# A change to a kernel

A Trainium2 kernel in Tile for eight cores. Each change is traced through the code before it is run; then its result is given, and at the end why.

## The inputs

From the reference program:

~~~python
D_MODEL = 2048
BATCH = 1
SEQ = 256
DEPTH = 1
DN_HEAD_DIM = 128
DN_HEADS = (D_MODEL // 2) // DN_HEAD_DIM
DN_WIDTH = DN_HEADS * DN_HEAD_DIM
CONV_WIDTH = 4
CHUNK = 64
POOL_WINDOWS = (2, 4, 8, 16)
POOL_GROUPS = len(POOL_WINDOWS)
POOL_WIDTH = D_MODEL - DN_WIDTH
POOL_GROUP_DIM = POOL_WIDTH // POOL_GROUPS
MIX_WIDTH = DN_WIDTH + POOL_WIDTH
IN_COLS = 4 * DN_WIDTH + 2 * DN_HEADS + POOL_WIDTH
N_EXPERTS = 16
N_GROUPS = 4
EXPERTS_PER_GROUP = N_EXPERTS // N_GROUPS
TOP_K = 2
D_EXPERT = 1024
DISPATCH_BLOCK = 128
PLE_DIM = 256
ALPHA = (2.0 * DEPTH) ** 0.25
BETA_INIT = (8.0 * DEPTH) ** -0.25
LN_EPS = 1e-5
RMS_EPS = 1e-6
kernel_name = "hybrid_deltanet_pool_groupmoe_deepnorm"
_drawn_inputs = setup_float32
def setup_float32(seed: int = 0) -> dict:
    key = jax.random.key(0)
    ks = jax.random.split(key, 24)
    f32 = jnp.float32
    nrm = lambda k, shape: jax.random.normal(k, shape, f32)
    dt = jnp.exp(jax.random.uniform(ks[5], (DEPTH, DN_HEADS), f32, math.log(1e-3), math.log(1e-1)))
    return {
        "x": nrm(ks[0], (BATCH, SEQ, D_MODEL)),
        "p": nrm(ks[1], (DEPTH, BATCH, SEQ, PLE_DIM)),
        "w_in": nrm(ks[2], (DEPTH, D_MODEL, IN_COLS)) * D_MODEL ** -0.5,
        "conv_w": nrm(ks[3], (DEPTH, CONV_WIDTH, 3 * DN_WIDTH)) * CONV_WIDTH ** -0.5,
        "a_log": jnp.log(jax.random.uniform(ks[4], (DEPTH, DN_HEADS), f32, 1.0, 16.0)),
        "dt_bias": dt + jnp.log(-jnp.expm1(-dt)),
        "dn_norm_w": 1.0 + 0.02 * nrm(ks[6], (DEPTH, DN_HEAD_DIM)),
        "pool_w": nrm(ks[7], (DEPTH, POOL_GROUPS, POOL_GROUP_DIM, POOL_GROUP_DIM)) * POOL_GROUP_DIM ** -0.5,
        "pool_scale": 1.0 + 0.1 * nrm(ks[8], (DEPTH, POOL_WIDTH)),
        "w_out": nrm(ks[9], (DEPTH, MIX_WIDTH, D_MODEL)) * (MIX_WIDTH ** -0.5 * BETA_INIT),
        "ln1_g": 1.0 + 0.02 * nrm(ks[10], (DEPTH, D_MODEL)),
        "ln1_b": 0.02 * nrm(ks[11], (DEPTH, D_MODEL)),
        "w_router": nrm(ks[12], (D_MODEL, N_EXPERTS)) * D_MODEL ** -0.5,
        "b_router": 0.01 * nrm(ks[13], (N_EXPERTS,)),
        "w_e_gate": nrm(ks[14], (DEPTH, N_EXPERTS, D_MODEL, D_EXPERT)) * D_MODEL ** -0.5,
        "w_e_up": nrm(ks[15], (DEPTH, N_EXPERTS, D_MODEL, D_EXPERT)) * D_MODEL ** -0.5,
        "w_e_down": nrm(ks[16], (DEPTH, N_EXPERTS, D_EXPERT, D_MODEL)) * (D_EXPERT ** -0.5 * BETA_INIT),
        "ln2_g": 1.0 + 0.02 * nrm(ks[17], (DEPTH, D_MODEL)),
        "ln2_b": 0.02 * nrm(ks[18], (DEPTH, D_MODEL)),
        "w_ple_proj": nrm(ks[19], (DEPTH, PLE_DIM, D_MODEL)) * (PLE_DIM ** -0.5 * BETA_INIT),
        "w_ple_gate": nrm(ks[20], (DEPTH, D_MODEL, D_MODEL)) * D_MODEL ** -0.5,
    }
def setup_float32(seed=0):
    import zlib
    import numpy as np
    out = dict(_drawn_inputs(seed))
    spreads = {}
    factors = {'dn_norm_w': 3.555, 'ln2_g': 2.948, 'ln2_b': 2.963}
    for name, (base, spread) in spreads.items():
        noise = np.random.default_rng([zlib.crc32(name.encode()), seed]).standard_normal(out[name].shape)
        drawn = base * np.exp(spread * noise) if base else spread * noise
        out[name] = __import__('jax').numpy.asarray(drawn.astype(out[name].dtype))
    for name, factor in factors.items():
        out[name] = (out[name] * factor).astype(out[name].dtype)
    return out
def setup_inputs():
    return {k: jnp.asarray(v).astype(jnp.bfloat16) for k, v in setup_float32(0).items()}
~~~

## The kernel

This version passes the check below. Parts that the changes do not touch are left out, as marked.

~~~python
import math
import ml_dtypes
import numpy as np
import concourse.bass as bass
import concourse.tile as tile
from concourse import mybir
from concourse.kernels.custom_comms.mesh import tile_mesh_allgather_device
BF = mybir.dt.bfloat16
F32 = mybir.dt.float32
F16 = mybir.dt.float16
I32 = mybir.dt.int32
ALU = mybir.AluOpType
ACT = mybir.ActivationFunctionType
AX = mybir.AxisListType
GROUP = [list(range(8))]
ALPHA = 2.0 ** 0.25
CORES = ("core_a", "core_b", "hbm")
WIN = 64
RING = 14
DEPTH = 4
DBG = None
def input_shard_spec():
# ... lines 23 to 55 left out
def kernel(tc, ins, outs):
# ... lines 57 to 61 left out
    SYNC = mybir.DependencyInfo(mybir.DependencyClass.Sync, mybir.DependencyReason.DATA)
    chain = []
    def wload(o, i):
        ins_ = nc.sync.dma_start(out=o, in_=i)
        if len(chain) >= DEPTH:
            tc.add_manual_dep(ins_.ins, chain[-DEPTH].ins.name, SYNC, reason="limit queued loads")
        chain.append(ins_)
        return ins_
    def dbg(name, ap):
        if DBG is not None:
            DBG(nc, name, ap)
    V, S, G, T = nc.vector, nc.scalar, nc.gpsimd, nc.tensor
    streams = iter(range(100))
    def allgather(o, i, pat):
        tile_mesh_allgather_device(tc, o, i, pat, replica_groups=GROUP, stream=next(streams))
    cpool_cm = tc.sbuf_pool(name="const", bufs=1)
    wpool_cm = tc.sbuf_pool(name="gu", bufs=1)
    ppool_cm = tc.psum_pool(name="psum", bufs=1)
    with cpool_cm as cp, wpool_cm as wp, ppool_cm as pp:
        def psum(name, shape=(128, 512), dt=F32):
            return pp.tile(list(shape), dt, name=name, tag="ps", bufs=4)
        def ctile(shape, dt, name, tag=None):
            return cp.tile(list(shape), dt, name=name, tag=tag or name)
        apool_cm = tc.sbuf_pool(name="pa", bufs=1)
        with apool_cm as ap_:
            def at(shape, dt, name, tag=None, bufs=1):
                return ap_.tile(list(shape), dt, name=name, tag=tag or name, bufs=bufs)
            ms_cm = tc.manual_schedule(engines={mybir.EngineType.PE})
            ms_cm.__enter__()
            wz = ctile([128, 512], BF, "wz")
            V.memset(wz[:], 0.0)
            S.preload_act_table_set("natural_log_exp_and_others")
            x = ctile([128, 2, 2048], BF, "x", "x8")
            xv = ins["x"][0].rearrange("(h p) d -> p h d", p=128)
            cb = ctile([128, 8, 128], BF, "cb")
            nc.scalar.dma_start(out=cb[:, 0:2].rearrange("p a b -> p (a b)"), in_=cb_d[:, 0:256])
            for q in range(4):
# ... lines 99 to 105 left out
            def load_head(t):
                for q in range(2):
                    wload(wq4[t][:, 8 * q:8 * q + 8], w_in[:, 8 * q:8 * q + 8, bass.ds(pid * 128 + t * 1024, 128)])
# ... lines 109 to 145 left out
            V.tensor_scalar(out=mneg[:], in0=uincl, scalar1=-1.0, scalar2=1e30, op0=ALU.add, op1=ALU.mult)
            eps6 = ctile([128, 4], F32, "eps6")
            V.memset(eps6[:, 0:1], 1e-6)
            V.memset(eps6[:, 1:2], math.log(128.0 ** -0.5))
            V.memset(eps6[:, 2:3], 1e-5)
            gu_ps = []
            for i in range(4):
                t_ = pp.tile([128, 2, 256], F32, name=f"gu_ps{i}")
                gu_ps.append(t_)
            wos = [at([128, 8, 256], BF, f"wo{w}", tag=f"wq{w}") for w in range(2)]
            wov = ins["w_out"][0].rearrange("(w r p) c -> p w r c", w=2, p=128)
            wload(wos[1][:], wov[:, 1])
            wload(wos[0][:], wov[:, 0])
            xs_ = at([128, 2, 256], BF, "xs_")
            wload(xs_[:], xv[:, :, bass.ds(pid * 256, 256)])
            lnrows = at([8, 4, 256], BF, "lnrows")
            for k, nm in enumerate(("ln1_g", "ln1_b", "ln2_g", "ln2_b")):
                nc.gpsimd.dma_start(out=lnrows[:, k, :], in_=ins[nm][0].rearrange("(r c) -> r c", r=8))
            wr = at([128, 16, 16], BF, "wr")
            nc.gpsimd.dma_start(out=wr[:], in_=ins["w_router"].rearrange("(p j) e -> p j e", j=16))
            ln1p = at([128, 2, 16], BF, "ln1p")
            nc.gpsimd.dma_start(out=ln1p[:, 0], in_=ins["ln1_g"][0].rearrange("(p j) -> p j", j=16))
            nc.gpsimd.dma_start(out=ln1p[:, 1], in_=ins["ln1_b"][0].rearrange("(p j) -> p j", j=16))
            wrs = at([128, 2, 16], BF, "wrs")
            nc.gpsimd.dma_start(out=wrs[:], in_=ins["w_router"][bass.ds(pid * 256, 256), :].rearrange("(k p) e -> p k e", p=128))
            brb = at([128, 16], BF, "brb")
            nc.gpsimd.dma_start(out=brb[:], in_=ins["b_router"].rearrange("(a e) -> a e", a=1).to_broadcast([128, 16]))
            g1s = at([128, 2], BF, "g1s")
            nc.gpsimd.dma_start(out=g1s[:], in_=ins["ln1_g"][0, bass.ds(pid * 256, 256)].rearrange("(k p) -> p k", p=128))
            g2s = at([128, 2], BF, "g2s")
            nc.gpsimd.dma_start(out=g2s[:], in_=ins["ln2_g"][0, bass.ds(pid * 256, 256)].rearrange("(k p) -> p k", p=128))
            lnsl = ctile([128, 4, 256], BF, "lnsl")
            for k, nm in enumerate(("ln1_g", "ln1_b", "ln2_g", "ln2_b")):
                nc.gpsimd.dma_start(out=lnsl[:, k, :], in_=ins[nm][:, bass.ds(pid * 256, 256)].to_broadcast([128, 256]))
            pb_ = at([128, 2, 256], BF, "pb_")
            wload(pb_[:], ins["p"][0, 0].rearrange("(h p) k -> p h k", p=128))
            wpp = at([128, 2, 256], BF, "wpp")
            wload(wpp[:], ins["w_ple_proj"][0].rearrange("(k p) c -> p k c", p=128))
            guw = []
            def load_gu(e):
                t_ = wp.tile([128, 2, 16, 128], BF, name=f"guw{e}", tag="guw", bufs=RING)
                for k, nm in enumerate(("w_e_gate", "w_e_up")):
                    for q in range(2):
                        wload(t_[:, k, 8 * q:8 * q + 8].rearrange("p (j t) c -> p j t c", t=2),
                              ins[nm][0, e].rearrange("(j p t) c -> p j t c", j=8, t=2)[:, 4 * q:4 * q + 4])
                guw.append(t_)
            for e in range(RING):
                load_gu(e)
            def warm(n, bank=2):
                for i in range(n):
                    T.matmul(gu_ps[(bank + i) % 4 if n == 8 else bank][:].rearrange("p a b -> p (a b)"), lhsT=wz[:, 0:128], rhs=wz[:], start=True, stop=True)
            warm(8, 0)
            xT = at([128, 8, 2, 256], BF, "xT")
            for j in range(8):
                pt = psum("xt_ps", (128, 2, 2, 128), BF)
                for t in range(2):
                    for h in range(2):
                        T.transpose(pt[:, t, h, :], x[:, h, j * 256 + t * 128:j * 256 + (t + 1) * 128], ident)
                (V.tensor_copy if j % 2 == 0 else S.copy)(out=xT[:, j].rearrange("p t n -> p (t n)"), in_=pt[:].rearrange("p t h n -> p (t h n)"))
            pcw = psum("pcw", (128, 3, 4), BF)
            for t in range(3):
                T.transpose(pcw[:, t, :], cw4[:, t, :], ident[0:4, 0:4])
            cwT = at([128, 12], F32, "cwT")
            V.tensor_copy(out=cwT[:], in_=pcw[:].rearrange("p a b -> p (a b)"))
# ... lines 210 to 216 left out
            PJ = [gu_ps[3][:, 0], gu_ps[0][:, 0], gu_ps[1][:, 0], gu_ps[0][:, 1]]
            PU = [gu_ps[2][:, 0], gu_ps[3][:, 1]]
            def projmm(t, c):
                mm(PJ[t], wq4[t][:, c, :], xT[:, c // 2, c % 2, :], c == 0, c == 15)
            def sigmoid(i, nm, shape=(128, 256)):
                s_ = at(list(shape), F32, nm)
                S.activation(out=s_[:], in_=i, func=ACT.Exp, scale=-1.0)
                S.activation(out=s_[:], in_=s_[:], func=ACT.Ln, bias=1.0)
                S.activation(out=s_[:], in_=s_[:], func=ACT.Exp, scale=-1.0)
                return s_
            CV = {}
            def conv(t):
                y = at([128, 256], F32, f"cv{t}")
                S.mul(out=y[:], in_=PJ[t], mul=cwT[:, 4 * t + 3:4 * t + 4])
                for d in (1, 2, 3):
                    V.scalar_tensor_tensor(out=y[:, d:256], in0=PJ[t][:, 0:256 - d], scalar=cwT[:, 4 * t + 3 - d:4 * t + 4 - d], in1=y[:, d:256], op0=ALU.mult, op1=ALU.add)
                CV[t] = (y, sigmoid(y[:], f"sg{t}"))
            def l2a(t):
                conv(t)
                y, sg = CV[t]
                V.tensor_mul(out=y[:], in0=y[:], in1=sg[:])
                sq = at([128, 256], BF, f"sq{t}")
                V.tensor_mul(out=sq[:], in0=y[:], in1=y[:])
                CV[t] = (y, sg, sq)
            def l2b(t, o):
                y, sg, sq = CV[t]
                pss = psum("pss", (128, 256))
                mm(pss[:], ones_b[:], sq[:], True, True)
                S.activation(out=sg[:], in_=pss[:], func=ACT.Ln, bias=eps6[:, 0:1])
                if t == 0:
                    S.activation(out=sg[:], in_=sg[:], func=ACT.Exp, scale=-0.5, bias=eps6[:, 1:2])
                else:
                    S.activation(out=sg[:], in_=sg[:], func=ACT.Exp, scale=-0.5)
                V.tensor_mul(out=o, in0=y[:], in1=sg[:])
# ... lines 251 to 262 left out
            F = []
            def fill(n):
                for _ in range(min(n, len(F))):
                    F.pop(0)()
            def f_v():
                conv(2)
                V.tensor_mul(out=vT[:], in0=CV[2][0][:], in1=CV[2][1][:])
            def f_q():
                l2b(0, qT)
                V.tensor_mul(out=qd1[:], in0=qT[:, 128:256], in1=egB[:])
            def f_aq():
                paq = psum("paq", (128, 2, 128))
                for h in range(2):
                    mm(paq[:, h], kT[:, h * 128:(h + 1) * 128], qT[:, h * 128:(h + 1) * 128], True, True)
                V.tensor_mul(out=aq[:], in0=paq[:], in1=dec[:])
            def umm(h, c):
                mm(PU[h], xT[:, c // 2, c % 2, h * 128:(h + 1) * 128], wu[:, c, :], c == 0, c == 15)
                if c == 15:
                    S.copy(out=u[:, h], in_=PU[h])
            def f_tk():
                ptk = psum("ptk", (128, 4, 128), F16)
                for h in range(2):
                    T.transpose(ptk[:, h], kT[:, h * 128:(h + 1) * 128], id16[:])
                    T.transpose(ptk[:, 2 + h], vT[:, h * 128:(h + 1) * 128], id16[:])
                V.tensor_scalar(out=kdec0[:], in0=ptk[:, 0], scalar1=dec[:, 0, 127:128], scalar2=None, op0=ALU.mult)
                V.tensor_copy(out=vt[:], in_=ptk[:, 2:4])
            def f_z():
                sgz = sigmoid(PJ[3], "sgz")
                V.scalar_tensor_tensor(out=zs[:], in0=PJ[3], scalar=nwf[:, 0:1], in1=sgz[:], op0=ALU.mult, op1=ALU.mult)
            def f_pd():
                pd = psum("pd", (128, 2, 256))
                for k in range(2):
                    mm(pd[:, k, :], u[:, 0, k * 128:(k + 1) * 128], mtab[:, 0, :], True, False)
                    mm(pd[:, k, 128:256], u[:, 1, k * 128:(k + 1) * 128], mtab[:, 1, 128:256], False, True)
                S.copy(out=dT[:], in_=pd[:])
            def f_yp():
                pyp = psum("pyp", (128, 256))
                for k in range(2):
                    mm(pyp[:], pw[:, k], dT[:, k], k == 0, k == 1)
                V.tensor_scalar(out=y1[:, 1], in0=pyp[:], scalar1=nwf[:, 1:2], scalar2=None, op0=ALU.mult)
                allgather(evp[:], y1[:, 1], "R p f -> S p R f")
            def later(f, *args):
                F.append(lambda: f(*args))
# ... lines 306 to 372 left out
            BT = at([128, 2, 128], BF, "BT")
            for h in range(2):
                V.scalar_tensor_tensor(out=BT[:, h], in0=pkk[:, h], scalar=beta[:, h:h + 1], in1=dec[:, h], op0=ALU.mult, op1=ALU.mult)
            def evac(h, o, i):
                if h == 0:
                    V.tensor_copy(out=o, in_=i)
                else:
                    S.copy(out=o, in_=i)
# ... lines 381 to 392 left out
            X, XT = [None, None], [None, None]
# ... lines 394 to 495 left out
            def mixT(w, ev, k):
                for R in range(8):
                    T.matmul(pmT[:, k], lhsT=wos[w][:, R, k * 128:(k + 1) * 128], rhs=ev[:, R, :], start=w == 1 and R == 0 and k == 0, stop=w == 0 and R == 7, skip_group_check=True)
            def mix(w, ev, h):
                for R in range(8):
                    T.matmul(pm[:, h], lhsT=ev[:, R, h * 128:(h + 1) * 128], rhs=wos[w][:, R, :], start=w == 1 and R == 0 and h == 0, stop=w == 0 and R == 7, skip_group_check=True)
# ... lines 502 to 549 left out
            with tc.issue_after(e2done.ins):
                plg = psum("plg", (128, 2, 2, 8), BF)
                for k in range(2):
                    for t in range(2):
                        T.transpose(plg[:, k, t, :], lnrows[:, k, t::2], ident[0:8, 0:8])
                gb1 = ctile([128, 2, 2, 8], F32, "gb1")
                V.tensor_copy(out=gb1[:], in_=plg[:])
                pl2 = psum("pl2", (128, 2, 2, 8), BF)
                for m in range(2):
                    for k in range(2):
                        T.transpose(pl2[:, m, k, :], lnrows[:, 2 + m, k * 128:(k + 1) * 128], ident[0:8, 0:8])
                gb2 = ctile([128, 2, 8, 2], BF, "gb2")
                V.tensor_copy(out=gb2[:].rearrange("p k r m -> p m k r"), in_=pl2[:])
                g2f = ctile([128, 2], F32, "g2f")
                V.tensor_copy(out=g2f[:], in_=g2s[:])
                ppT = psum("ppT", (128, 2, 2, 128), BF)
                for h in range(2):
                    for k in range(2):
                        T.transpose(ppT[:, k, h], pb_[:, h, k * 128:(k + 1) * 128], ident)
                pT = at([128, 2, 256], BF, "pT")
                S.copy(out=pT[:], in_=ppT[:].rearrange("p k h n -> p k (h n)"))
                hp = ctile([128, 2, 256], F32, "hp")
                for h in range(2):
                    ppp = psum("ppp", (128, 256))
                    for k in range(2):
                        mm(ppp[:], pT[:, k, h * 128:(h + 1) * 128], wpp[:, k], k == 0, k == 1)
                    S.mul(out=hp[:, h], in_=ppp[:], mul=0.5)
                hpb = ctile([128, 2, 256], F32, "hpb")
                io = ctile([128, 512], F16, "io")
                G.iota(io[:], [[1, 512]], base=0, channel_multiplier=0, allow_small_or_imprecise_dtypes=True)
                tm = ctile([128, 2, 16], F32, "tm")
                ti = ctile([128, 32], F32, "ti")
                G.iota(ti[:], [[0, 2], [1, 16]], base=0, channel_multiplier=0, allow_small_or_imprecise_dtypes=True)
                tiv = ti[:].rearrange("p (h e) -> p h e", h=2)
                V.tensor_scalar(out=tm[:], in0=tiv, scalar1=-(2.0 ** -21), scalar2=1.0, op0=ALU.mult, op1=ALU.add)
                pat = ctile([128, 32], F32, "pat")
                V.tensor_scalar(out=pat[:], in0=ti[:], scalar1=0.5, scalar2=None, op0=ALU.is_gt)
            warm(10, 3)
        bpool_cm = tc.sbuf_pool(name="pb", bufs=1, reuse_waits="tile")
        dpool_cm = tc.sbuf_pool(name="pdn", bufs=1, reuse_waits="tile")
        with dpool_cm as dp:
          hall = dp.tile([128, 9, 512], BF, name="hall")
          hidT = dp.tile([128, 768], BF, name="hidT")
          CwT = dp.tile([128, 4, 256], BF, name="CwT")
          ax1 = dp.tile([128, 2, 256], F32, name="ax1")
          axT = dp.tile([128, 2, 256], F32, name="axT")
          with bpool_cm as bp:
            def bt(shape, dt, name):
                return bp.tile(list(shape), dt, name=name)
# ... lines 599 to 677 left out
            mm(ppos[:, 2], ones_b[:], scn[:, 1], False, True)
            warm(5)
            pk = bt([128, 2, 2], F32, "pk")
            jk = bt([128, 2, 16], F32, "jk")
            P = bt([128, 2, 512], BF, "P")
            P1 = bt([128, 2, 512], BF, "P1")
            for h in range(2):
                for i, kk in enumerate((k1f, k2f)):
                    V.scalar_tensor_tensor(out=jk[:, h], in0=kk[:, h], scalar=1.0, in1=ppos[:, h], op0=ALU.mult, op1=ALU.mult, accum_out=pk[:, i, h:h + 1])
            for h in range(2):
                V.tensor_scalar(out=P1[:, h], in0=io[:], scalar1=pk[:, 0, h:h + 1], scalar2=None, op0=ALU.is_equal)
                lastP = V.scalar_tensor_tensor(out=P[:, h], in0=io[:], scalar=pk[:, 1, h:h + 1], in1=P1[:, h], op0=ALU.is_equal, op1=ALU.add)
            cnt = bt([128, 3, 16], I32, "cnt")
            with tc.issue_after(lastP.ins):
                V.tensor_copy(out=cnt[:, 0:2], in_=ppos[:, 2:4])
                V.tensor_reduce(out=cnt[:, 2, 0:8], in_=ppos[:, 3].rearrange("p (a b) -> p a b", b=2), axis=AX.X, op=ALU.max)
            xg = bt([128, 17 * 512], BF, "xg")
            V.memset(xg[:, 8192:8704], 0.0)
            xgv = xg[:, 0:8192].rearrange("p (r t n) -> p r t n", t=2, n=512)
            pxgs = {}
            def disp(i, h):
                R, t = i // 2, i % 2
                if h == 0:
                    pxgs[i] = psum("pxg")
                mm(pxgs[i][:], ns[h][R // 2][:, (R % 2) * 256 + t:(R % 2 + 1) * 256:2], P[:, h], h == 0, h == 1)
                if h == 0:
                    return
                if t == 0:
                    V.tensor_scalar(out=xgv[:, R, t, :], in0=pxgs[i][:], scalar1=gb1[:, 0, t, R:R + 1], scalar2=gb1[:, 1, t, R:R + 1], op0=ALU.mult, op1=ALU.add)
                else:
                    S.activation(out=xgv[:, R, t, :], in_=pxgs[i][:], func=ACT.Identity, scale=gb1[:, 0, t, R:R + 1], bias=gb1[:, 1, t, R:R + 1])
            for i in range(3):
# ... lines 710 to 715 left out
            tc.keep_in_program_order(S.preload_act_table_set("silu_and_others"))
            dbg("xg", xgv)
            _, st_pe = nc.values_load_multi_w_load_instructions(cnt[0:1, 0, :], [mybir.EngineType.PE], min_val=0, max_val=512, skip_runtime_bounds_check_because="an expert's first row is a sum of counts, at most 512")
            _, nn_pe = nc.values_load_multi_w_load_instructions(cnt[0:1, 2, 0:8], [mybir.EngineType.PE], min_val=0, max_val=256, skip_runtime_bounds_check_because="an expert has at most 256 tokens")
            _, st_v = nc.values_load_multi_w_load_instructions(cnt[0:1, 0, :], [mybir.EngineType.DVE], min_val=0, max_val=512, skip_runtime_bounds_check_because="an expert's first row is a sum of counts, at most 512")
            _, st_a = nc.values_load_multi_w_load_instructions(cnt[0:1, 0, :], [mybir.EngineType.Activation], min_val=0, max_val=512, skip_runtime_bounds_check_because="an expert's first row is a sum of counts, at most 512")
            gsem = tc.alloc_semaphore("gsem")
            xes = {}
            def window(e):
                xe = bp.tile([128, 2, 16, WIN], BF, name="xe", bufs=2)
                for q in range(2):
                    w_ = V.tensor_copy(out=xe[:, q], in_=xg[:, bass.ds(st_v[e + q], 8192)].rearrange("p (c n) -> p c n", n=512)[:, :, 0:WIN])
                    xes.setdefault("first", w_)
                xes[e] = xe
            window(0)
            firstx = xes["first"]
            with tc.issue_after(firstx.ins):
                V.memset(hall[:, 8, :], 0.0)
                for h in range(2):
                    V.tensor_tensor(out=hpb[:, h], in0=hp[:, h], in1=lnsl[:, 3], op=ALU.add)
            for e in range(0, 16, 2):
                for k in range(2):
                    if e + k >= RING:
                        load_gu(e + k)
                if e + 2 < 16:
                    window(e + 2)
                xe = xes[e]
                gus = [gu_ps[(e + q) % 4] for q in range(2)]
                with tc.tile_critical(done={(gsem, 1): [wz, *gus, guw[e], guw[e + 1], xe]}):
                    with T.If(nn_pe[e // 2] > WIN):
                        def over(c, first, lastc):
                            for q in range(2):
                                for k in range(2):
                                    if c is None:
                                        l_, r_ = wz[:, 0:128], wz[:, 0:256 - WIN]
                                    else:
                                        l_ = guw[e + q][:, k].rearrange("p c n -> p (c n)")[:, bass.ds(c * 128, 128)]
                                        r_ = xg[:, bass.ds(st_pe[e + q] + c * 512 + WIN, 256 - WIN)]
                                    mm(gus[q][:, k, WIN:256], l_, r_, first, lastc)
                        over(None, True, False)
                        with T.Fori(0, 16) as c:
                            over(c, False, False)
                        over(None, False, True)
                    for q in range(2):
                        for k in range(2):
                            for c in range(16):
                                last = mm(gus[q][:, k, 0:WIN], guw[e + q][:, k, c, :], xe[:, q, c, :], c == 0, c == 15)
                    last.then_inc(gsem, 1)
                for q in range(2):
                    h1 = bp.tile([128, 256], F32, name="h1", bufs=2)
                    S.activation(out=h1[:], in_=gus[q][:, 0], func=ACT.Silu)
                    V.tensor_tensor(out=hidT[:, bass.ds(st_v[e + q], 256)], in0=h1[:], in1=gus[q][:, 1], op=ALU.mult)
            with tc.issue_after(firstx.ins):
                wsum = bt([128, 2], F32, "wsum")
                wk = bt([128, 2, 2], F32, "wk")
                for i, kk in enumerate((k1f, k2f)):
                    V.tensor_tensor(out=jk[:], in0=kk, in1=ex[:], op=ALU.mult)
                    V.tensor_reduce(out=wk[:, i], in_=jk[:], axis=AX.X, op=ALU.add)
                V.tensor_tensor(out=wsum[:], in0=wk[:, 0], in1=wk[:, 1], op=ALU.add)
                V.reciprocal(out=wsum[:], in_=wsum[:])
                V.tensor_tensor(out=wk[:], in0=wk[:], in1=wsum[:].unsqueeze(1).to_broadcast([128, 2, 2]), op=ALU.mult)
                wd_ = bt([128, 2], F32, "wd_")
                V.tensor_tensor(out=wd_[:], in0=wk[:, 0], in1=wk[:, 1], op=ALU.subtract)
# ... lines 779 to 786 left out
                for h in range(2):
                    V.tensor_scalar(out=ax1[:, h], in0=r32[:, h], scalar1=rstd[:, h:h + 1], scalar2=nmr[:, h:h + 1], op0=ALU.mult, op1=ALU.add)
                    V.scalar_tensor_tensor(out=ax1[:, h], in0=ax1[:, h], scalar=ALPHA, in1=lnsl[:, 0], op0=ALU.mult, op1=ALU.mult)
                    V.scalar_tensor_tensor(out=ax1[:, h], in0=lnsl[:, 1], scalar=ALPHA, in1=ax1[:, h], op0=ALU.mult, op1=ALU.add)
                    pxt = psum("pxt", (128, 2, 128))
                    for k in range(2):
                        T.transpose(pxt[:, k], ax1[:, h, k * 128:(k + 1) * 128], identf[:])
                    V.tensor_copy(out=axT[:, :, h * 128:(h + 1) * 128], in_=pxt[:])
                for k in range(2):
                    V.tensor_scalar(out=axT[:, k], in0=axT[:, k], scalar1=g2f[:, k:k + 1], scalar2=None, op0=ALU.mult)
          epool_cm = tc.sbuf_pool(name="pe", bufs=1, reuse_waits="tile")
          with epool_cm as ep:
            def et(shape, dt, name):
                return ep.tile(list(shape), dt, name=name)
            wds = []
            for e in range(0, 16, 2):
                t_ = wp.tile([128, 2, 8, 256], BF, name=f"wd{e}", tag="guw", bufs=RING)
                for k in range(2):
                    for q in range(2):
                        wload(t_[:, k, 4 * q:4 * q + 4], ins["w_e_down"][0, e + k].rearrange("(r p) c -> p r c", p=128)[:, 4 * q:4 * q + 4])
                wds.append(t_)
            allgather(hall[:, 0:8, :], hidT[:, 0:512], "R p f -> S p R f")
            YT = [et([128, 768], BF, f"YT{k}") for k in range(2)]
            dsem = tc.alloc_semaphore("dsem")
            wg = wp.tile([128, 8, 2, 256], BF, name="wg", tag="guw", bufs=RING)
            wgv = ins["w_ple_gate"][0].rearrange("(r k p) c -> p r k c", r=8, k=2)
            wload(wg[:, 0:4], wgv[:, 0:4])
            wload(wg[:, 4:8], wgv[:, 4:8])
            warm(20)
            ms_cm.__exit__(None, None, None)
            ms2 = tc.manual_schedule(engines={mybir.EngineType.PE, mybir.EngineType.DVE, mybir.EngineType.Activation})
            ms2.__enter__()
            mh = et([128, 2], F32, "mh")
            V.memset(mh[:, 0:1], -0.5)
            V.memset(mh[:, 1:2], 0.5)
            hes = []
            hf = hall[:].rearrange("p r n -> p (r n)")
            def hwin(e):
                he = ep.tile([128, 2, 8, WIN], BF, name=f"he{e}")
                for q in range(2):
                    V.tensor_copy(out=he[:, q], in_=hf[:, bass.ds(st_v[e + q], 4096)].rearrange("p (r n) -> p r n", n=512)[:, :, 0:WIN])
                hes.append(he)
            hwin(0)
            hwin(2)
            for e in range(0, 16, 2):
                wdt = wds[e // 2]
                if e > 8:
                    for i in range(2):
                        T.matmul(gu_ps[e % 4][:].rearrange("p a b -> p (a b)"), lhsT=wz[:, 0:128], rhs=wz[:], start=True, stop=True)
                yps = [gu_ps[(e + q) % 4] for q in range(2)]
                if e + 4 < 16:
                    hwin(e + 4)
                he = hes[e // 2]
                with tc.tile_critical(done={(dsem, 1): [wz, *yps, wdt, he]}):
                    with T.If(nn_pe[e // 2] > WIN):
                        def over2(c, first, lastc):
                            for q in range(2):
                                for k in range(2):
                                    if c is None:
                                        l_, r_ = wz[:, 0:128], wz[:, 0:256 - WIN]
                                    else:
                                        l_ = wdt[:, q].rearrange("p r c -> p (r c)")[:, bass.ds(c * 256 + k * 128, 128)]
                                        r_ = hf[:, bass.ds(st_pe[e + q] + c * 512 + WIN, 256 - WIN)]
                                    mm(yps[q][:, k, WIN:256], l_, r_, first, lastc)
                        over2(None, True, False)
                        with T.Fori(0, 8) as c:
                            over2(c, False, False)
                        over2(None, False, True)
                    for q in range(2):
                        for k in range(2):
                            for R in range(8):
                                last = mm(yps[q][:, k, 0:WIN], wdt[:, q, R, k * 128:(k + 1) * 128], he[:, q, R, :], R == 0, R == 7)
                    last.then_inc(dsem, 1)
                for q in range(2):
                    V.tensor_copy(out=YT[0][:, bass.ds(st_v[e + q], 256)], in_=yps[q][:, 0])
                    S.copy(out=YT[1][:, bass.ds(st_a[e + q], 256)], in_=yps[q][:, 1])
            Y = et([128, 4, 256], BF, "Y")
            warm(4, 0)
            for g in range(2):
                py_ = psum("py_", (128, 2, 2, 128), BF)
                for q in range(2):
                    for k in range(2):
                        T.transpose(py_[:, q, k], YT[k][:, (2 * g + q) * 128:(2 * g + q + 1) * 128], ident)
                (V.tensor_copy if g == 0 else S.copy)(out=Y[:, 2 * g:2 * g + 2], in_=py_[:].rearrange("p q k c -> p q (k c)"))
            r2 = et([128, 2, 256], F32, "r2")
            jk2 = et([128, 256], F32, "jk2")
            ev4 = []
            warm(2, 1)
            for h in range(2):
                hs = slice(h * 128, (h + 1) * 128)
                e4i = et([128, 130], F32, f"e4i{h}")
                e4b = e4i[:, 0:128].bitcast(BF)
                pr2 = psum("pr2", (128, 256))
# ... lines 880 to 887 left out
                for k in range(2):
                    V.scalar_tensor_tensor(out=e4b[:, k * 128:(k + 1) * 128], in0=prt2[:, k], scalar=g2f[:, k:k + 1], in1=axT[:, k, hs], op0=ALU.mult, op1=ALU.add)
                ev = et([128, 8, 130], F32, f"ev4{h}")
                allgather(ev[:], e4i[:], "R p f -> S p R f")
                ev4.append(ev)
            dbg("r2", r2[:])
            ov = out[0].rearrange("(h p) (r c) -> p r h c", p=128, r=8)
            r2g = et([128, 2, 256], F32, "r2g")
            for h in range(2):
                V.tensor_tensor(out=r2g[:, h], in0=r2[:, h], in1=lnsl[:, 2], op=ALU.mult)
            pgw2 = psum("pgw2", (2, 256))
            for R in range(8):
                for k in range(2):
                    mm(pgw2[:], gb2[:, k, R, :], wg[:, R, k, :], R == 0 and k == 0, R == 7 and k == 1)
            gw = et([2, 256], F32, "gw")
            S.copy(out=gw[:], in_=pgw2[:])
            ms = [et([128, 2], F32, f"ms{h}") for h in range(2)]
            va2 = [et([128, 2], F32, f"va2{h}") for h in range(2)]
            rs2 = [et([128, 2], F32, f"rs2{h}") for h in range(2)]
            msT = [et([2, 128], F32, f"msT{h}") for h in range(2)]
            x2 = et([128, 2, 256], F32, "x2")
            lo = et([128, 2, 256], F32, "lo")
            pg = [psum("pg", (128, 256)) for h in range(2)]
            def stat(h):
                sm2 = et([128, 2], F32, f"sm2{h}")
                V.tensor_reduce(out=sm2[:], in_=ev4[h][:, :, 128:130].rearrange("p r f -> p f r"), axis=AX.X, op=ALU.add)
                V.tensor_scalar(out=ms[h][:, 0:1], in0=sm2[:, 0:1], scalar1=-1.0 / 2048, scalar2=None, op0=ALU.mult)
                V.tensor_scalar(out=va2[h][:, 0:1], in0=sm2[:, 1:2], scalar1=1.0 / 2048, scalar2=None, op0=ALU.mult)
                V.scalar_tensor_tensor(out=va2[h][:, 1:2], in0=ms[h][:, 0:1], scalar=ms[h][:, 0:1], in1=va2[h][:, 0:1], op0=ALU.mult, op1=ALU.min)
                V.tensor_scalar(out=va2[h][:, 0:1], in0=va2[h][:, 0:1], scalar1=va2[h][:, 1:2], scalar2=1e-5, op0=ALU.subtract, op1=ALU.add)
                G.tensor_tensor(out=rs2[h][:, 0:1], in0=va2[h][:, 0:1], in1=mh[:, 0:1], op=ALU.pow)
            def stat2(h):
                V.tensor_mul(out=ms[h][:, 1:2], in0=va2[h][:, 0:1], in1=rs2[h][:, 0:1])
                V.tensor_scalar(out=rs2[h][:, 1:2], in0=rs2[h][:, 0:1], scalar1=0.5, scalar2=None, op0=ALU.mult)
            def gate(h, Rs):
                for R in Rs:
                    for k in range(2):
                        mm(pg[h][:], ev4[h][:, R, k * 64:(k + 1) * 64].bitcast(BF), wg[:, R, k, :], R == 0 and k == 0, False)
            def msrow(h):
                pms = psum("pms", (2, 128))
                T.transpose(pms[:], ms[h][:], identf[:])
                S.copy(out=msT[h][:], in_=pms[:])
            def close(h):
                mm(pg[h][:], msT[h][:], gw[:], False, True)
                S.activation(out=lo[:, h], in_=pg[h][:], func=ACT.Tanh, scale=rs2[h][:, 1:2])
            def normed(h):
                V.scalar_tensor_tensor(out=x2[:, h], in0=lnsl[:, 2], scalar=ms[h][:, 0:1], in1=r2g[:, h], op0=ALU.mult, op1=ALU.add)
                V.scalar_tensor_tensor(out=x2[:, h], in0=x2[:, h], scalar=rs2[h][:, 0:1], in1=hpb[:, h], op0=ALU.mult, op1=ALU.add)
            def store(h):
                V.tensor_mul(out=lo[:, h], in0=lo[:, h], in1=hp[:, h])
                e5i = et([128, 256], BF, f"e5i{h}")
                V.tensor_tensor(out=e5i[:], in0=lo[:, h], in1=x2[:, h], op=ALU.add)
                ev5 = et([128, 8, 256], BF, f"ev5{h}")
                allgather(ev5[:], e5i[:], "R p f -> S p R f")
                nc.sync.dma_start(out=ov[:, :, h, :], in_=ev5[:])
# ... lines 943 to 959 left out
~~~

## The check

Each version is built for the chip and then run in the instruction-level simulator with its race detector on. The run must end, and the outputs must be finite and agree with the reference within bounds. A version can fail by a data race, a semaphore race, a deadlock, NaN or inf, wrong values, a read of memory that it has not written, or a refusal by the build. The simulator fills memory that was never written with NaN and refuses most reads of bytes that still belong to an earlier tile. Tile gives a tile its slot at its first write; tiles of one tag take their slots in the order in which the code first writes them, while other ready work may be reordered; a deadlock over slots is found when the kernel is built.

## Change 1, to the kernel above

~~~diff
--- before.py
+++ after.py
@@ -157,7 +157,6 @@
             wload(wos[1][:], wov[:, 1])
             wload(wos[0][:], wov[:, 0])
             xs_ = at([128, 2, 256], BF, "xs_")
-            wload(xs_[:], xv[:, :, bass.ds(pid * 256, 256)])
             lnrows = at([8, 4, 256], BF, "lnrows")
             for k, nm in enumerate(("ln1_g", "ln1_b", "ln2_g", "ln2_b")):
                 nc.gpsimd.dma_start(out=lnrows[:, k, :], in_=ins[nm][0].rearrange("(r c) -> r c", r=8))
@@ -175,12 +174,8 @@
             g2s = at([128, 2], BF, "g2s")
             nc.gpsimd.dma_start(out=g2s[:], in_=ins["ln2_g"][0, bass.ds(pid * 256, 256)].rearrange("(k p) -> p k", p=128))
             lnsl = ctile([128, 4, 256], BF, "lnsl")
-            for k, nm in enumerate(("ln1_g", "ln1_b", "ln2_g", "ln2_b")):
+            for k, nm in enumerate(("ln1_g", "ln1_b")):
                 nc.gpsimd.dma_start(out=lnsl[:, k, :], in_=ins[nm][:, bass.ds(pid * 256, 256)].to_broadcast([128, 256]))
-            pb_ = at([128, 2, 256], BF, "pb_")
-            wload(pb_[:], ins["p"][0, 0].rearrange("(h p) k -> p h k", p=128))
-            wpp = at([128, 2, 256], BF, "wpp")
-            wload(wpp[:], ins["w_ple_proj"][0].rearrange("(k p) c -> p k c", p=128))
             guw = []
             def load_gu(e):
                 t_ = wp.tile([128, 2, 16, 128], BF, name=f"guw{e}", tag="guw", bufs=RING)
@@ -195,6 +190,7 @@
                 for i in range(n):
                     T.matmul(gu_ps[(bank + i) % 4 if n == 8 else bank][:].rearrange("p a b -> p (a b)"), lhsT=wz[:, 0:128], rhs=wz[:], start=True, stop=True)
             warm(8, 0)
+            G.tensor_copy(out=xs_[:], in_=x[:, :, bass.ds(pid * 256, 256)])
             xT = at([128, 8, 2, 256], BF, "xT")
             for j in range(8):
                 pt = psum("xt_ps", (128, 2, 2, 128), BF)
@@ -562,19 +558,6 @@
                 V.tensor_copy(out=gb2[:].rearrange("p k r m -> p m k r"), in_=pl2[:])
                 g2f = ctile([128, 2], F32, "g2f")
                 V.tensor_copy(out=g2f[:], in_=g2s[:])
-                ppT = psum("ppT", (128, 2, 2, 128), BF)
-                for h in range(2):
-                    for k in range(2):
-                        T.transpose(ppT[:, k, h], pb_[:, h, k * 128:(k + 1) * 128], ident)
-                pT = at([128, 2, 256], BF, "pT")
-                S.copy(out=pT[:], in_=ppT[:].rearrange("p k h n -> p k (h n)"))
-                hp = ctile([128, 2, 256], F32, "hp")
-                for h in range(2):
-                    ppp = psum("ppp", (128, 256))
-                    for k in range(2):
-                        mm(ppp[:], pT[:, k, h * 128:(h + 1) * 128], wpp[:, k], k == 0, k == 1)
-                    S.mul(out=hp[:, h], in_=ppp[:], mul=0.5)
-                hpb = ctile([128, 2, 256], F32, "hpb")
                 io = ctile([128, 512], F16, "io")
                 G.iota(io[:], [[1, 512]], base=0, channel_multiplier=0, allow_small_or_imprecise_dtypes=True)
                 tm = ctile([128, 2, 16], F32, "tm")
@@ -690,7 +673,9 @@
             cnt = bt([128, 3, 16], I32, "cnt")
             with tc.issue_after(lastP.ins):
                 V.tensor_copy(out=cnt[:, 0:2], in_=ppos[:, 2:4])
-                V.tensor_reduce(out=cnt[:, 2, 0:8], in_=ppos[:, 3].rearrange("p (a b) -> p a b", b=2), axis=AX.X, op=ALU.max)
+                V.tensor_reduce(out=cnt[:, 2, 0:1], in_=ppos[:, 3, 0:2], axis=AX.X, op=ALU.max)
+                V.tensor_reduce(out=cnt[:, 2, 1:4], in_=ppos[:, 3, 2:14].rearrange("p (a b) -> p a b", b=4), axis=AX.X, op=ALU.max)
+                V.tensor_reduce(out=cnt[:, 2, 4:5], in_=ppos[:, 3, 14:16], axis=AX.X, op=ALU.max)
             xg = bt([128, 17 * 512], BF, "xg")
             V.memset(xg[:, 8192:8704], 0.0)
             xgv = xg[:, 0:8192].rearrange("p (r t n) -> p r t n", t=2, n=512)
@@ -716,35 +701,35 @@
             tc.keep_in_program_order(S.preload_act_table_set("silu_and_others"))
             dbg("xg", xgv)
             _, st_pe = nc.values_load_multi_w_load_instructions(cnt[0:1, 0, :], [mybir.EngineType.PE], min_val=0, max_val=512, skip_runtime_bounds_check_because="an expert's first row is a sum of counts, at most 512")
-            _, nn_pe = nc.values_load_multi_w_load_instructions(cnt[0:1, 2, 0:8], [mybir.EngineType.PE], min_val=0, max_val=256, skip_runtime_bounds_check_because="an expert has at most 256 tokens")
+            _, nn_pe = nc.values_load_multi_w_load_instructions(cnt[0:1, 2, 0:5], [mybir.EngineType.PE], min_val=0, max_val=256, skip_runtime_bounds_check_because="an expert has at most 256 tokens")
             _, st_v = nc.values_load_multi_w_load_instructions(cnt[0:1, 0, :], [mybir.EngineType.DVE], min_val=0, max_val=512, skip_runtime_bounds_check_because="an expert's first row is a sum of counts, at most 512")
             _, st_a = nc.values_load_multi_w_load_instructions(cnt[0:1, 0, :], [mybir.EngineType.Activation], min_val=0, max_val=512, skip_runtime_bounds_check_because="an expert's first row is a sum of counts, at most 512")
             gsem = tc.alloc_semaphore("gsem")
             xes = {}
-            def window(e):
-                xe = bp.tile([128, 2, 16, WIN], BF, name="xe", bufs=2)
-                for q in range(2):
+            SECS = [(0, 2), (2, 4), (6, 4), (10, 4), (14, 2)]
+            def window(i):
+                e, m = SECS[i]
+                xe = bp.tile([128, 4, 16, WIN], BF, name="xe", bufs=2)
+                for q in range(m):
                     w_ = V.tensor_copy(out=xe[:, q], in_=xg[:, bass.ds(st_v[e + q], 8192)].rearrange("p (c n) -> p c n", n=512)[:, :, 0:WIN])
                     xes.setdefault("first", w_)
-                xes[e] = xe
+                xes[i] = xe
             window(0)
             firstx = xes["first"]
             with tc.issue_after(firstx.ins):
                 V.memset(hall[:, 8, :], 0.0)
-                for h in range(2):
-                    V.tensor_tensor(out=hpb[:, h], in0=hp[:, h], in1=lnsl[:, 3], op=ALU.add)
-            for e in range(0, 16, 2):
-                for k in range(2):
+            for i, (e, m) in enumerate(SECS):
+                for k in range(m):
                     if e + k >= RING:
                         load_gu(e + k)
-                if e + 2 < 16:
-                    window(e + 2)
-                xe = xes[e]
-                gus = [gu_ps[(e + q) % 4] for q in range(2)]
-                with tc.tile_critical(done={(gsem, 1): [wz, *gus, guw[e], guw[e + 1], xe]}):
-                    with T.If(nn_pe[e // 2] > WIN):
+                if i + 1 < len(SECS):
+                    window(i + 1)
+                xe = xes[i]
+                gus = gu_ps[0:m] if i % 2 == 0 else [psum("gus", (128, 2, 256)) for q in range(m)]
+                with tc.tile_critical(done={(gsem, 1): [wz, *gus, *guw[e:e + m], xe, xg]}):
+                    with T.If(nn_pe[i] > WIN):
                         def over(c, first, lastc):
-                            for q in range(2):
+                            for q in range(m):
                                 for k in range(2):
                                     if c is None:
                                         l_, r_ = wz[:, 0:128], wz[:, 0:256 - WIN]
@@ -756,12 +741,12 @@
                         with T.Fori(0, 16) as c:
                             over(c, False, False)
                         over(None, False, True)
-                    for q in range(2):
+                    for q in range(m):
                         for k in range(2):
                             for c in range(16):
                                 last = mm(gus[q][:, k, 0:WIN], guw[e + q][:, k, c, :], xe[:, q, c, :], c == 0, c == 15)
                     last.then_inc(gsem, 1)
-                for q in range(2):
+                for q in range(m):
                     h1 = bp.tile([128, 256], F32, name="h1", bufs=2)
                     S.activation(out=h1[:], in_=gus[q][:, 0], func=ACT.Silu)
                     V.tensor_tensor(out=hidT[:, bass.ds(st_v[e + q], 256)], in0=h1[:], in1=gus[q][:, 1], op=ALU.mult)
@@ -798,20 +783,26 @@
           with epool_cm as ep:
             def et(shape, dt, name):
                 return ep.tile(list(shape), dt, name=name)
-            wds = []
-            for e in range(0, 16, 2):
-                t_ = wp.tile([128, 2, 8, 256], BF, name=f"wd{e}", tag="guw", bufs=RING)
-                for k in range(2):
+            wds = {}
+            for e, m in [(i, 2) for i in range(0, 14, 2)] + [(14, 1), (15, 1)]:
+                t_ = wp.tile([128, m, 8, 256], BF, name=f"wd{e}", tag="guw", bufs=RING)
+                for k in range(m):
                     for q in range(2):
                         wload(t_[:, k, 4 * q:4 * q + 4], ins["w_e_down"][0, e + k].rearrange("(r p) c -> p r c", p=128)[:, 4 * q:4 * q + 4])
-                wds.append(t_)
+                    wds[e + k] = (t_, k)
             allgather(hall[:, 0:8, :], hidT[:, 0:512], "R p f -> S p R f")
             YT = [et([128, 768], BF, f"YT{k}") for k in range(2)]
             dsem = tc.alloc_semaphore("dsem")
+            pb_ = et([128, 2, 256], BF, "pb_")
+            wload(pb_[:], ins["p"][0, 0].rearrange("(h p) k -> p h k", p=128))
+            wpp = et([128, 2, 256], BF, "wpp")
+            wload(wpp[:], ins["w_ple_proj"][0].rearrange("(k p) c -> p k c", p=128))
             wg = wp.tile([128, 8, 2, 256], BF, name="wg", tag="guw", bufs=RING)
             wgv = ins["w_ple_gate"][0].rearrange("(r k p) c -> p r k c", r=8, k=2)
             wload(wg[:, 0:4], wgv[:, 0:4])
             wload(wg[:, 4:8], wgv[:, 4:8])
+            for k, nm in enumerate(("ln2_g", "ln2_b")):
+                wload(lnsl[:, 2 + k, :], ins[nm][:, bass.ds(pid * 256, 256)].to_broadcast([128, 256]))
             warm(20)
             ms_cm.__exit__(None, None, None)
             ms2 = tc.manual_schedule(engines={mybir.EngineType.PE, mybir.EngineType.DVE, mybir.EngineType.Activation})
@@ -821,47 +812,63 @@
             V.memset(mh[:, 1:2], 0.5)
             hes = []
             hf = hall[:].rearrange("p r n -> p (r n)")
-            def hwin(e):
-                he = ep.tile([128, 2, 8, WIN], BF, name=f"he{e}")
-                for q in range(2):
+            DSECS = [(0, 2, 0), (2, 4, 1), (6, 4, 2), (10, 2, 3), (12, 2, 3), (14, 1, 4), (15, 1, 4)]
+            def hwin(i):
+                if i >= len(DSECS):
+                    return
+                e, m, _ = DSECS[i]
+                he = ep.tile([128, m, 8, WIN], BF, name=f"he{e}")
+                for q in range(m):
                     V.tensor_copy(out=he[:, q], in_=hf[:, bass.ds(st_v[e + q], 4096)].rearrange("p (r n) -> p r n", n=512)[:, :, 0:WIN])
                 hes.append(he)
             hwin(0)
-            hwin(2)
-            for e in range(0, 16, 2):
-                wdt = wds[e // 2]
-                if e > 8:
-                    for i in range(2):
-                        T.matmul(gu_ps[e % 4][:].rearrange("p a b -> p (a b)"), lhsT=wz[:, 0:128], rhs=wz[:], start=True, stop=True)
-                yps = [gu_ps[(e + q) % 4] for q in range(2)]
-                if e + 4 < 16:
-                    hwin(e + 4)
-                he = hes[e // 2]
-                with tc.tile_critical(done={(dsem, 1): [wz, *yps, wdt, he]}):
-                    with T.If(nn_pe[e // 2] > WIN):
+            hwin(1)
+            for i, (e, m, c_) in enumerate(DSECS):
+                nb = (m + 1) // 2
+                if i in (1, 3, 4):
+                    bk = [psum("yb", (128, 2, 256)) for _ in range(2 * nb)]
+                elif i == 6:
+                    bk = gu_ps[2:4]
+                else:
+                    bk = gu_ps[0:2 * nb]
+                yv = lambda q, k: bk[k * nb + q // 2][:, q % 2]
+                if i > 2:
+                    for _ in range(2 if m > 1 else 1):
+                        T.matmul(bk[0][:].rearrange("p a b -> p (a b)"), lhsT=wz[:, 0:128], rhs=wz[:], start=True, stop=True)
+                hwin(i + 2)
+                he = hes[i]
+                wt = lambda q: wds[e + q][0][:, wds[e + q][1]]
+                tl = list({id(wds[e + q][0]): wds[e + q][0] for q in range(m)}.values())
+                with tc.tile_critical(done={(dsem, 1): [wz, *bk, *tl, he, hall]}):
+                    with T.If(nn_pe[c_] > WIN):
                         def over2(c, first, lastc):
-                            for q in range(2):
+                            for q in range(m):
                                 for k in range(2):
                                     if c is None:
                                         l_, r_ = wz[:, 0:128], wz[:, 0:256 - WIN]
                                     else:
-                                        l_ = wdt[:, q].rearrange("p r c -> p (r c)")[:, bass.ds(c * 256 + k * 128, 128)]
+                                        l_ = wt(q).rearrange("p r c -> p (r c)")[:, bass.ds(c * 256 + k * 128, 128)]
                                         r_ = hf[:, bass.ds(st_pe[e + q] + c * 512 + WIN, 256 - WIN)]
-                                    mm(yps[q][:, k, WIN:256], l_, r_, first, lastc)
+                                    mm(yv(q, k)[:, WIN:256], l_, r_, first, lastc)
                         over2(None, True, False)
                         with T.Fori(0, 8) as c:
                             over2(c, False, False)
                         over2(None, False, True)
-                    for q in range(2):
+                    for q in range(m):
                         for k in range(2):
                             for R in range(8):
-                                last = mm(yps[q][:, k, 0:WIN], wdt[:, q, R, k * 128:(k + 1) * 128], he[:, q, R, :], R == 0, R == 7)
+                                last = mm(yv(q, k)[:, 0:WIN], wt(q)[:, R, k * 128:(k + 1) * 128], he[:, q, R, :], R == 0, R == 7)
                     last.then_inc(dsem, 1)
-                for q in range(2):
-                    V.tensor_copy(out=YT[0][:, bass.ds(st_v[e + q], 256)], in_=yps[q][:, 0])
-                    S.copy(out=YT[1][:, bass.ds(st_a[e + q], 256)], in_=yps[q][:, 1])
+                for q in range(m):
+                    V.tensor_copy(out=YT[0][:, bass.ds(st_v[e + q], 256)], in_=yv(q, 0))
+                    S.copy(out=YT[1][:, bass.ds(st_a[e + q], 256)], in_=yv(q, 1))
+            ppT = psum("ppT", (128, 2, 2, 128), BF)
+            for h in range(2):
+                for k in range(2):
+                    T.transpose(ppT[:, k, h], pb_[:, h, k * 128:(k + 1) * 128], ident)
+            pT = et([128, 2, 256], BF, "pT")
+            S.copy(out=pT[:], in_=ppT[:].rearrange("p k h n -> p k (h n)"))
             Y = et([128, 4, 256], BF, "Y")
-            warm(4, 0)
             for g in range(2):
                 py_ = psum("py_", (128, 2, 2, 128), BF)
                 for q in range(2):
@@ -871,7 +878,12 @@
             r2 = et([128, 2, 256], F32, "r2")
             jk2 = et([128, 256], F32, "jk2")
             ev4 = []
-            warm(2, 1)
+            hp = et([128, 2, 256], F32, "hp")
+            ppp = gu_ps[1]
+            for h in range(2):
+                for k in range(2):
+                    mm(ppp[:, h], pT[:, k, h * 128:(h + 1) * 128], wpp[:, k], k == 0, k == 1)
+            S.mul(out=hp[:], in_=ppp[:], mul=0.5)
             for h in range(2):
                 hs = slice(h * 128, (h + 1) * 128)
                 e4i = et([128, 130], F32, f"e4i{h}")
@@ -895,6 +907,9 @@
             r2g = et([128, 2, 256], F32, "r2g")
             for h in range(2):
                 V.tensor_tensor(out=r2g[:, h], in0=r2[:, h], in1=lnsl[:, 2], op=ALU.mult)
+            hpb = et([128, 2, 256], F32, "hpb")
+            for h in range(2):
+                V.tensor_tensor(out=hpb[:, h], in0=hp[:, h], in1=lnsl[:, 3], op=ALU.add)
             pgw2 = psum("pgw2", (2, 256))
             for R in range(8):
                 for k in range(2):
~~~

### Trace

1. Hunks in diff order.
 - `wload(xs_...)` goes. Later `G.tensor_copy(out=xs_[:], in_=x[:, :, bass.ds(pid * 256, 256)])` fills it.
 - The early `lnsl` loop fills rows 0 and 1 only. The `pb_` and `wpp` loads move to pool `pe`, and `lnsl` rows 2 and 3 are loaded late.
 - `ppT`, `pT`, `ppp`, `hp`, `hpb` leave pools `pa`/`const` and move to `pe`.
 - `cnt[:, 2, 0:5]` now holds five maxima.
 - Gate: five sections `SECS`, a wider `xe`, odd sections in `psum("gus", (128, 2, 256))`, `xg` in the done list.
 - Down: `wds` becomes nine tiles. There are seven sections, with banks from `psum("yb", ...)` or `gu_ps`, a new `yv` layout, and `hall` in the done list.
 - `warm(4, 0)` and `warm(2, 1)` go, and `hp` is computed in `gu_ps[1]`.

2. `xs_`. The old source was `xv[:, :, pid*256 ...]` with `xv` as "(h p) d -> p h d". The tile `x` is [128, 2, 2048] and is loaded from `xv`, so the slice is the same data, [128, 2, 256] BF on both sides. GpSimd reads and writes SBUF here, which is legal. The register offset reaches at most 7*256+256 = 2048, in bounds. Tile orders the copy after the loads of `x`, and the next user of tag "x8" after the copy. Closed.

3. `lnsl`. Rows 2 and 3 are written by the two late `wload`s. The printed readers are `r2g` (row 2), `hpb` (row 3) and `normed` (row 2), all later in code. The early `hpb` reader of row 3 is removed. The gate-phase `ax1` lines read rows 0 and 1, which are still loaded early. No cast occurs. Closed on the printed lines.

4. Counts. `ppos[:, 3, 0:2]` gives entry 0; `2:14` by 4 gives entries 1..3 for experts 2-5, 6-9, 10-13; `14:16` gives entry 4. `SECS` has the same five sets, and `DSECS` third members 0,1,2,3,3,4,4 map (10,2) and (12,2) to entry 3 and 14, 15 to entry 4. The loaded range `0:5` is fully written. Closed.

5. Ring of 14. Gate tiles 0..13 fill the slots, and guw14 and guw15 take those of guw0 and guw1, used by section 0. The nine `wd` tiles take the slots of guw2..guw10 and `wg` that of guw11. Each waits for an earlier section only. A `wd` pair is 2*8*256*2 = 8192 bytes, the same as a guw tile, so the slot does not grow. Could `pb_`, in the space of pool `pb`, close a cycle through the `chain` of DEPTH 4? Its wait is on gate-phase users, whose loads come earlier in the chain. No cycle is seen.

6. Space. `xe` grows from 4096 to 8192 bytes in two buffers, +8192; `const` loses `hp` and `hpb`, 4096. Pool `pe` gains 1024*3+2048*2 = 7168, again against 4096. `he` totals 16384 as before. The full total cannot be formed because other tiles are in omitted lines.

7. Down bank layout. With m=4, nb=2: (q,k) goes to bank k*2+q//2, half q%2. For k=0, q=0..3: banks 0,0,1,1; for k=1: banks 2,2,3,3. No overlap. With m=2, nb=1: bank k, half q. With m=1: bank k, half 0. Two groups in one bank, in the `If`: `over2(None, True, False)` starts q=0 and then q=1 in the same bank, so the second start clears the first's bits. The first's value there is zero, and c=0 then overwrites and sets the bits; c=1..7 add. The Trainium skill's PSUM page states that `first_mm` clears bits over the bank, not data, so finished halves survive. Values hold.

8. Which bytes of the new banks are written? Gate section 1: e=2, m=4, `gus` = four fresh tiles of tag "ps", bufs=4. If `nn_pe[1] > WIN` is false, the only matmuls are `mm(gus[q][:, k, 0:WIN], ...)`, columns 0..63 of each half. Then `S.activation(out=h1[:], in_=gus[q][:, 0], func=ACT.Silu)` reads columns 0..255, and the multiply reads `gus[q][:, 1]` in full. Columns 64..255 of both halves have no write under this tile.

9. Was that so before? The old `gus` were always from `gu_ps`, tiles of bufs=1 allocated once. `warm(8, 0)` writes all 512 columns of each of the four banks, so stale columns belonged to the same tile and were finite. The new tiles take slots last held by other "ps" tiles (`pxg` was among the latest), so columns 64..255 still hold the earlier tile's bytes. No memset or warm matmul touches `gus` in sections 1 and 3.

10. Is the `If` perhaps taken? Its `over(None, True, False)` would zero columns 64..255, and the loop would fill them. There are 256 tokens with TOP_K 2 over 16 experts, a mean of 32 per expert; `b_router` has scale 0.01 and router weights are random. A count above 64 is twice the mean, and WIN = 64 was chosen so the branch is rare. Sections 1 and 3 would both need it. Counts themselves are not printed, so this is likely, not certain.

11. Does the finite content excuse it? In value, yes: the garbage columns of `hidT` at `st+64..` are overwritten by the next expert's write at its start, or fall past 512. But the check refuses most reads of bytes still owned by an earlier tile, whatever the consumer does with them.

12. The same question in down. Section 1 (`yb`, four tiles) writes 0:64 of each half, and `V.tensor_copy(... in_=yv(q, 0))` reads 256 columns. In sections 3 and 4 the warm matmul for i > 2 fills only `bk[0]`; `bk[1]`, read through `yv(q, 1)` by `S.copy`, has only 0:64 of each half. Same fault, met later.

13. Remaining. Slot deadlock: section 1 needs all four "ps" slots; `ppos` is last read at `cnt`, and the `pxg` tiles are read in `disp`, all earlier. Section 3 waits on readers of section 1. `pxt` is written after section 4 in PE program order. Closed. `hp` in `gu_ps[1]`: full halves written by two sequential groups, then read whole. Closed. `gsem`/`dsem`: one increment per section on the last matmul, with `*gus`, `*bk`, `xg`, `hall` listed. Nothing wrong seen.

14. Weighing. The first suspect met is Silu on `gus` in gate section 1, reading columns 64..255 that no instruction wrote for that tile when the branch is skipped. Space is a lesser unknown. The forecast is a refused read of an earlier tile's data. With the branch skipped, a pass would need the checker lenient on this.

Verdict before the run: it reads memory that it has not written, or goes out of bounds (chance of passing: 24 in 100).

### Result

The version read memory that it had not written, or went out of bounds.

~~~text
concourse.bass_interp.WorkerFailure: Worker process crashed during simulation: 1 (exit code 1), 2 (exit code 1), 3 (exit code 1), 4 (exit code 1), 5 (exit code 1), 6 (exit code 1), 7 (exit code 1), 8 (exit code 1)
Worker 1 raised RuntimeError: Attempt to read data for psum tensor gus_1368 (id: 75) accessed memory that's potentially conflicting with
- pxg_1135 (line 82, id: 72)
(The other workers' errors are in this exception's `raised`, and on stderr.)
~~~

## Trying a fix

Step 8 found it: gus_1368 is a gate tile of section 1 or 3, and pxg_1135 is the earlier "ps" owner of its unwritten columns 64..255. Step 12 finds the same slip in yb. Each fresh bank needs one full write before its section.

~~~diff
--- before.py
+++ after.py
@@ -727,4 +727,7 @@
                 xe = xes[i]
                 gus = gu_ps[0:m] if i % 2 == 0 else [psum("gus", (128, 2, 256)) for q in range(m)]
+                if i % 2 == 1:
+                    for g_ in gus:
+                        T.matmul(g_[:].rearrange("p a b -> p (a b)"), lhsT=wz[:, 0:128], rhs=wz[:], start=True, stop=True)
                 with tc.tile_critical(done={(gsem, 1): [wz, *gus, *guw[e:e + m], xe, xg]}):
                     with T.If(nn_pe[i] > WIN):
@@ -833,7 +836,6 @@
                     bk = gu_ps[0:2 * nb]
                 yv = lambda q, k: bk[k * nb + q // 2][:, q % 2]
-                if i > 2:
-                    for _ in range(2 if m > 1 else 1):
-                        T.matmul(bk[0][:].rearrange("p a b -> p (a b)"), lhsT=wz[:, 0:128], rhs=wz[:], start=True, stop=True)
+                for b_ in (bk if i in (1, 3, 4) else bk[0:int(i > 4)]):
+                    T.matmul(b_[:].rearrange("p a b -> p (a b)"), lhsT=wz[:, 0:128], rhs=wz[:], start=True, stop=True)
                 hwin(i + 2)
                 he = hes[i]
~~~

Each zero matmul writes all 512 columns of its bank, so the Silu, the multiply and both YT copies read zeros beyond column 63 when the branch is skipped. Gate sections 1 and 3 and down section 1 gain four matmuls each; down sections 3 and 4 keep two. No tile is added, and the slots wait only for earlier readers. A later fault in the moved ple work could still have been hidden. Chance of passing: 83 in 100.

The patched version passed the check.

The run confirms that one full zero write per fresh bank, in `gus` and in `yb`, is enough for the check; it was not run on a chip. No run tested the `yb` hunk alone. The patch cures the fault: the columns beyond 63 now hold zeros when the branch is skipped. It keeps the wider sections and their banks. It costs twelve more TensorE matmuls, while down sections 3 and 4 spread their two over both banks.

## Why change 1 failed

In this check, most reads must stay within what was written under the tile's present name. That rule comes from the check, which refuses most reads of bytes that still belong to an earlier tile. Before the change, `gu_ps` tiles allocated once and filled by `warm(8, 0)` made the same partial write acceptable.

The code suggests that the stale values reached no output: `allgather` sends `hidT[:, 0:512]`, where later experts overwrite them. Not run on a chip.

The trace in hindsight. Steps 8 and 9 decided it, and step 9 named `pxg` as a likely earlier holder. Step 11 rightly separated value from ownership. Step 1 is wrong in one detail: `ppT` and `ppp` are PSUM tiles before and after (`ppp` becomes `gu_ps[1]`), so they did not move from `pa`/`const` to `pe`; the forecast did not rest on it. Step 10 rested on an estimate of counts; the result settles that some worker read a `gus` tile with columns left unwritten. Step 6's space total rested on left-out lines; this version reached simulation, so space did not stop it. Step 12's `yb` reads were not reached in that run; the patched version fills those banks too.

To carry over. When a matmul output that is only partly written moves from a once-allocated, fully warmed PSUM tile to a rotating tag, compare the columns written on the branch-not-taken path with the columns read.
